# A change to a kernel

A Trainium2 kernel in raw Bass. Each change is traced through the code before it is run; then its result is given, and at the end why.

## The inputs

From the reference program:

~~~python
D_MODEL = 1024
BATCH = 1
SEQ = 1024
DEPTH = 1
N_META = 16
GRID_W = 64
HEAD_DIM = 64
N_Q_HEADS = 8
N_KV_HEADS = 2
GQA_GROUP = N_Q_HEADS // N_KV_HEADS
ATTN_WIDTH = N_Q_HEADS * HEAD_DIM
KV_WIDTH = N_KV_HEADS * HEAD_DIM
FOURIER_GROUPS = 8
FOURIER_GROUP_DIM = 64
FOURIER_WIDTH = FOURIER_GROUPS * FOURIER_GROUP_DIM
MIX_WIDTH = FOURIER_WIDTH + ATTN_WIDTH
IN_WIDTH = 2 * FOURIER_WIDTH + ATTN_WIDTH + 2 * KV_WIDTH + ATTN_WIDTH
SPLIT_POINTS = (FOURIER_WIDTH, 2 * FOURIER_WIDTH, 2 * FOURIER_WIDTH + ATTN_WIDTH,
                2 * FOURIER_WIDTH + ATTN_WIDTH + KV_WIDTH,
                2 * FOURIER_WIDTH + ATTN_WIDTH + 2 * KV_WIDTH)
Q_BLOCK = 128
ROPE_THETA = 10000.0
AXIS_ROT_DIM = HEAD_DIM // 2
AXIS_N_FREQ = AXIS_ROT_DIM // 2
EPS = 1e-6
PLE_DIM = 256
D_MIX = D_MODEL
RET_HEADS = 4
RET_HEAD_DIM = 128
RET_WIDTH = RET_HEADS * RET_HEAD_DIM
RET_CHUNK = 128
MLA_HEADS = 8
MLA_NOPE_DIM = 64
MLA_ROPE_DIM = 32
MLA_V_DIM = 64
MLA_Q_LORA = 384
def setup_inputs(seed=0):
    out = dict(first_inputs(seed))
    for name, value in second_inputs(seed + 1).items():
        if name != "x":
            out[name + "_2"] = value
    return out
def setup_inputs(seed=0):
    import zlib
    import numpy as np
    out = dict(_drawn_inputs(seed))
    spreads = {}
    factors = {'b_fmix': 3.725,
     'q_norm_g': 8.0,
     'k_norm_g': 8.0,
     'mla_q_norm_2': 7.703,
     'mla_kv_norm_2': 5.123,
     'ple_norm_2': 3.581,
     'b_ple_gate_2': 8.0,
     'ret_gn_w_2': 8.0}
    for name, (base, spread) in spreads.items():
        noise = np.random.default_rng([zlib.crc32(name.encode()), seed]).standard_normal(out[name].shape)
        drawn = base * np.exp(spread * noise) if base else spread * noise
        out[name] = __import__('jax').numpy.asarray(drawn.astype(out[name].dtype))
    for name, factor in factors.items():
        out[name] = (out[name] * factor).astype(out[name].dtype)
    return out
~~~

## The kernel

This version passes the check below. Parts that the changes do not touch are left out, as marked.

~~~python
from contextlib import ExitStack
import numpy as np
import concourse.bass as bass
from concourse import mybir
F32 = mybir.dt.float32
F32R = mybir.dt.float32r
BF16 = mybir.dt.bfloat16
I32 = mybir.dt.int32
ALU = mybir.AluOpType
ACT = mybir.ActivationFunctionType
AX = mybir.AxisListType
P = 128
# ... lines 13 to 16 left out
KT = D // P
# ... lines 18 to 26 left out
RH = 4
MH_ = 8
MQK = 96
HALF = 512
NSLAB = 18 + 8 + 4 * RH + 6 + MH_ + 8 + 6 * (DFF // 256) + 2 + 8
LOADS = []
def _stage(first, count, times=1):
    at = len(LOADS)
# ... lines 35 to 37 left out
S_OUT1 = _stage(18, 8, 2)
S_RET = _stage(26, 4 * RH)
S_LORA = _stage(42, 6)
S_MLA = _stage(48, MH_)
S_OUT2 = _stage(56, 8, 2)
S_FFN = _stage(64, 4, 2)
_stage(68, 6 * (DFF // 256) - 4)
S_PLEP = _stage(130, 2)
S_PLEG = _stage(132, 8)
NLOAD = len(LOADS)
# ... lines 48 to 58 left out
        self.sem, self.step, self.value, self.at, self.counted = sem, step, 0, {}, False
    def up(self, *names):
        self.value += self.step
        for n in names:
            assert not self.counted or self.at[n] == self.value, n
            self.at[n] = self.value
        return self.sem, self.step
    def on(self, name):
        return self.sem, self.at[name] if self.counted else self.at.get(name, self.step)
# ... lines 68 to 70 left out
    def then_inc(self, sem, by):
        return self
    def wait_ge(self, sem, value):
        return self
# ... lines 75 to 78 left out
def two_block_kernel(nc, xT, pT, pos, slabs, cols, squares, rope1, dft, wf, cd, outT):
    with ExitStack() as ctx:
        base = 16512
        top = 207 * 1024
        def at(name, shape, dt, kb):
            size = int(np.prod(shape[1:])) * (2 if dt == BF16 else 4)
            assert int(kb * 1024) + size <= top, (name, kb, size)
            return nc.alloc_sbuf_tensor_at(name, shape, dt, offset=base + int(kb * 1024))
# ... lines 87 to 91 left out
        RAW = at("wraw", [P, 2, 1024], F32, 0)
        WH = [at(f"wh{j}", [P, 1024], F32R, 8 + 4 * j) for j in range(2)]
        WL = [at(f"wl{j}", [P, 1024], F32R, 16 + 4 * j) for j in range(2)]
        COLS = at("cols", [P, NCOL], F32, 24)
        SQC = at("sqc", [P, 4, P], F32, 24.5)
# ... lines 97 to 138 left out
        MH = at("mh", [P, KT, T], F32R, 27)
        ML = at("ml", [P, KT, T], F32R, 59)
        H = at("h", [P, KT, T], F32, 92)
# ... lines 142 to 149 left out
        N1 = [at(f"n1{j}", [P, T], F32, 199 + 4 * j) for j in range(2)]
# ... lines 151 to 175 left out
        LTH = at("lth", [P, 8, HALF], F32R, 108)
        LTL = at("ltl", [P, 8, HALF], F32R, 172)
# ... lines 178 to 181 left out
        MOT = at("mot", [P, HALF], F32, 200)
        CMB = at("cmb", [P, 2, P], BF16, 202)
        CMF = at("cmf", [P, 1, P], F32, 203)
        O2 = at("o2", [P, KT, T], F32, 172)
        SQ4 = at("sq4", [P, 4, HALF], F32, 140)
        N2 = [at(f"n2{j}", [P, T], F32, 124 + 4 * j) for j in range(2)]
        ACC3 = at("acc3", [P, T], F32, 132)
        RS2 = at("rs2", [P, T], F32, 136)
        HBH = [at(f"hbh{j}", [P, 2, T], F32R, 124 + 16 * j) for j in range(2)]
# ... lines 191 to 202 left out
        PS = [ctx.enter_context(nc.psum_tensor(f"ps{n}", [P, 2, HALF], F32)) for n in "abcd"]
        A, B, C, Dp = range(4)
        MUL, ADD, SUB, MAX = ALU.mult, ALU.add, ALU.subtract, ALU.max
        psum = signal("psum_written")
        acted = signal("act_written")
        vec = signal("dve_written")
        pooled = signal("pool_written")
        raw = [signal(f"slab_landed{j}", 16) for j in range(2)]
# ... lines 211 to 217 left out
        def col(name, j=0, lo=0, hi=P):
            return COLS[lo:hi, COL[name] + j:COL[name] + j + 1]
        def halves(p):
            return [(PS[p][:, 0, :], 0, HALF), (PS[p][:, 1, :], HALF, HALF)]
# ... lines 222 to 228 left out
        def pieces(p, m):
# ... lines 230 to 241 stand in the diff
                        e.wait_ge(*hi(kt))
                    if pas == 1 and lo is not None:
                        e.wait_ge(*lo(kt))
                    for o, c0, cn in outs:
                        t = e.matmul(o, lhsT=lw, rhs=xx(kt, c0, cn), start=n == 0, stop=n == total - 1,
                                     skip_group_check=True)
                    n += 1
            t.then_inc(*(psum.up(name, ("used", s)) if used else psum.up(name)))
        def split(e, s):
            j = s % 2
            e.wait_ge(*raw[j].on(s))
            if s >= 2:
                e.wait_ge(*psum.on(("used", s - 2)))
            e.tensor_tensor(WH[j][:, :], RAW[:, j, :], ONE[:, 0:1].to_broadcast([P, 1024]), MUL
# ... lines 256 to 261 stand in the diff
                rows = P if c < 8 else META
                t = e.matmul(PS[pair][0:rows, bank, c * w:c * w + w], lhsT=tile[:, c * P:c * P + rows], rhs=rhs,
                             start=first and c == 0, stop=last, skip_group_check=True)
            t.then_inc(*psum.up(name))
        def token_root(e, pair, n, w, name, meta=False, off=0):
            o = 18 * off
            t = e.activation(TOK[:, o:o + 8 * w], PS[pair][:, 0, 0:8 * w], ACT.Sqrt, scale=1.0 / n, bias=col("eps"))
            if meta:
                m = slice(o + 8 * w, o + 9 * w)
                t = e.activation(TOK[0:META, m], PS[pair][0:META, 0, 8 * w:9 * w], ACT.Sqrt, scale=1.0 / n,
# ... lines 272 to 287 left out
        def spread(e, pair, rb, name, meta=None):
# ... lines 289 to 293 left out
        def place_all(e, pair, src, name, meta=None):
# ... lines 295 to 301 left out
        def half(x, h):
            return x[:, h * HALF:h * HALF + HALF]
        def mine4(x, h):
            return x[:, 4 * h:4 * h + 4]
        def half_sums(e, pair, tile, h, name, first=True, last=True):
# ... lines 307 to 322 left out
        def low_on_pool(m):
            return m in (2, 5)
        def xh(kt, c, n):
            return XH[:, kt, c:c + n]
        def xl(kt, c, n):
# ... lines 328 to 400 left out
        def pe_f_in(e):
            for j in range(4):
# ... lines 403 to 406 left out
                project(e, S_IN1 + j, full, xh, xl, thirds(*((A, C), (B, Dp))[j % 2]), ("f_in", j),
                        hi=lambda kt: acted.on(("x high", kt)), lo=x_low)
# ... lines 409 to 425 left out
        def act_head_norm(e, j):
            pair = norm_pair[j]
# ... lines 428 to 433 left out
        def pe_head_norm(e, j):
            pair = norm_pair[j]
# ... lines 436 to 445 left out
        def dve_turn(e, j):
# ... lines 447 to 454 left out
            for q4 in range(4):
                lo, src = 32 * q4, 32 * (q4 ^ 1)
# ... lines 457 to 462 left out
        def dve_head_norm(e, j):
            pair, out = norm_pair[j], K1 if j == 0 else Q1[:, j - 1, :]
# ... lines 465 to 878 left out
        def dve_angles(e, inv, pi, ang, kround, red, name):
# ... lines 880 to 883 left out
            e.tensor_scalar(kround, kround, MAGIC, None, SUB).then_inc(*vec.up((name, 2)))
# ... lines 885 to 900 left out
        def pe_out1(e):
            for n in range(16):
# ... lines 903 to 905 left out
                project(e, S_OUT1 + n, full, mh, ml, [(quarter(n), h * HALF, HALF)], ("out1", n),
                        hi=lambda kt: acted.on(("mix1", "high", kt, h)), lo=lambda kt: vec.on(("mix1", "low", kt, h)))
                if n == 8:
                    pe_h_sums(e, 0)
                if n == 9:
                    pe_h_spread(e, 0)
            for h in range(2):
                for j, (pair, name) in enumerate(((A, "rk"), (B, "rv"))):
# ... lines 914 to 923 stand in the diff
            half_sums(e, C, ACC1, h, ("h sums1", h))
            half_sums(e, Dp, ACC2, h, ("h sums2", h))
# ... lines 926 to 929 left out
        def act_out1(e):
            e.wait_ge(*vec.on(("gated", NG - 1)))
            for m in range(KT):
                load(e, f"h{m}", H[:, m, :], xT[m][:, 0:T])
            load(e, "pos", PI[:, :], pos.broadcast_to((P, T)))
            act_split_half(e, GT, 0, "mix1")
# ... lines 936 to 941 stand in the diff
                dst = half(ACC1, h) if m == 0 else half(RS1, n % 2)
                e.activation(dst, half(H[:, m, :], h), ACT.Square).then_inc(*acted.up(("h1 sq", n)))
# ... lines 944 to 949 left out
                        act_n2(e, m, 0)
# ... lines 951 to 959 stand in the diff
        def act_h_roots(e, h):
# ... lines 961 to 965 left out
        def act_n2(e, m, h):
            e.wait_ge(*vec.on(("n2", m, h)))
# ... lines 968 to 974 stand in the diff
            for n in range(16):
                h, m = divmod(n, 8)
# ... lines 977 to 982 stand in the diff
                if n == 3:
# ... lines 984 to 999 left out
                e.wait_ge(*acted.on(("h1 sq", n)))
                if m == 0:
                    e.tensor_scalar(half(ACC2, h), half(ACC1, h), GSQ[:, 0:1], None, MUL).then_inc(*vec.up(("acc1", n)))
                else:
                    e.wait_ge(*vec.on(("acc1", n - 1)))
# ... lines 1005 to 1017 stand in the diff
            r1, r12 = mine4(R1, h), mine4(R12, h)
# ... lines 1019 to 1028 left out
        def dve_n2(e, m, h):
            if m >= 2:
                e.wait_ge(*n2_low(m - 2, h))
            e.scalar_tensor_tensor(out=half(N1[m % 2], h), in0=half(H[:, m, :], h), scalar=GG[:, m:m + 1],
                                   in1=PS[Dp][:, h, :], op0=MUL, op1=MUL).then_inc(*vec.up(("n2", m, h)))
        def dve_n2_low(e, m, h):
            e.wait_ge(*acted.on(("n2 high", m, h)))
            e.tensor_tensor(half(ML[:, m, :], h), half(N1[m % 2], h), half(MH[:, m, :], h), SUB
                            ).then_inc(*vec.up(("n2 low", m, h)))
        def dve_hn(e, m, h):
# ... lines 1039 to 1050 stand in the diff
            return x[:, n * CH:n * CH + CH]
        def place(pair, n):
            return PS[pair][:, n // 4, (n % 4) * CH:(n % 4) * CH + CH]
        def chunks(x):
            return x.rearrange("p (n c) -> p n c", c=CH)
        def pe_retention(e, h):
            s = S_RET + 4 * h
            if h >= 1:
                e.wait_ge(*vec.on(("ret out", h - 1)))
                project(e, s, full, mh, ml, halves(A), ("rk", h))
                e.wait_ge(*vec.on(("rg", h - 1)))
                project(e, s + 1, full, mh, ml, halves(B), ("rv", h))
# ... lines 1063 to 1073 left out
            if h == 0:
                e.wait_ge(*vec.on(("n2", KT - 1, 1)))
# ... lines 1076 to 1102 left out
        def act_retention(e, h):
            e.wait_ge(*psum.on(("rk", h)))
            if h == 0:
                e.wait_ge(*vec.on(("n2 low", KT - 1, 1)))
# ... lines 1107 to 1117 stand in the diff
            if h == 0:
                e.wait_ge(*landed[f"spill{KT - 1}"].on("all"))
# ... lines 1120 to 1125 stand in the diff
            e.tensor_tensor(dst[0:64, :], RRAW[64:128, :], SIN2[64:128, :], MUL)
            e.tensor_tensor(dst[64:128, :], RRAW[0:64, :], SIN2[0:64, :], MUL).then_inc(*vec.up((name + " crossed", h)))
            e.wait_ge(*vec.on((name + " crossed", h)))
            e.tensor_tensor(dst[:, :], dst[:, :], RT1[:, :], ADD).then_inc(*vec.up((name, h)))
        def dve_retention(e, h):
            if h >= 1:
                e.wait_ge(*psum.on(("ret out", h - 1)))
            else:
# ... lines 1134 to 1146 stand in the diff
            e.tensor_tensor(chunks(RRAW[:, :]), chunks(RQ[:, :]), RX[:, h, :].unsqueeze(1).to_broadcast([P, NCH, CH]), MUL)
# ... lines 1148 to 1153 left out
            for n in range(NCH - 1):
                e.wait_ge(*vec.on(("state", h, n)))
                e.scalar_tensor_tensor(out=chunk(RV, n + 1), in0=chunk(RV, n), scalar=col("gch", h), in1=place(C, n),
                                       op0=MUL, op1=ADD
# ... lines 1158 to 1161 left out
        def pe_latents(e):
            for n in range(6):
# ... lines 1164 to 1182 left out
                if 1 <= n < 5:
                    e.wait_ge(*acted.on(("gn sq", n - 1)))
# ... lines 1185 to 1189 left out
                if n == 4:
                    e.wait_ge(*vec.on("q sq sum"))
                    e.wait_ge(*vec.on(("gn mean", 3)))
                    token_sums(e, C, LSQ[0], SQC[:, 1, 0:1], 1, "q sums")
            e.wait_ge(*vec.on("kv sq sum"))
            e.wait_ge(*vec.on(("gn scaled", 3)))
            token_sums(e, Dp, LSQ[3], SQC[:, 1, 0:1], 1, "kv sums")
# ... lines 1197 to 1200 left out
        def act_latents(e):
            e.wait_ge(*vec.on(("ret out", RH - 1)))
# ... lines 1203 to 1208 stand in the diff
                    e.activation(LSQ[n][:, :], both(p), ACT.Square).then_inc(*acted.up(("lora", n)))
                else:
                    e.activation(KRR[:, :], both(p), ACT.Copy).then_inc(*acted.up(("lora", n)))
                if n < 4:
                    e.wait_ge(*vec.on(("gn mean", n)))
                    if n >= 2:
                        e.wait_ge(*psum.on(("gn sums", n - 2)))
                    e.activation(GS[n % 2][:, :], MX[:, n, :], ACT.Square).then_inc(*acted.up(("gn sq", n)))
                if 1 <= n < 5:
                    e.wait_ge(*psum.on(("gn sums", n - 1)))
# ... lines 1219 to 1223 left out
                if n == 4:
                    e.wait_ge(*psum.on("q sums"))
                    token_root(e, C, 3 * P, 1, "q root", off=1)
            e.wait_ge(*psum.on("kv sums"))
# ... lines 1228 to 1233 left out
            for j in range(2):
                e.activation(QKS[j][2][64:96, :], KRR[64:96, :], ACT.Copy).then_inc(*acted.up(("kr high", j)))
            e.wait_ge(*vec.on("kr low"))
            load(e, "mask", CMF[:, :, :], squares[4:5].rearrange("n p c -> p n c"))
        def dve_head_mean(e, n):
            e.wait_ge(*psum.on(("gn mean", n)))
            e.tensor_tensor(MX[:, n, :], MX[:, n, :], both(C), SUB).then_inc(*vec.up(("gn mean", n)))
# ... lines 1241 to 1246 left out
                                   ).then_inc(*vec.up(("gn out", n)))
# ... lines 1248 to 1253 stand in the diff
                    dve_head_mean(e, n)
# ... lines 1255 to 1263 left out
                if n == 4:
                    e.wait_ge(*acted.on(("lora", 2)))
                    e.tensor_tensor(LSQ[0][:, :], LSQ[0][:, :], LSQ[1][:, :], ADD).then_inc(*vec.up("q sq two"))
                    e.wait_ge(*vec.on("q sq two"))
                    e.tensor_tensor(LSQ[0][:, :], LSQ[0][:, :], LSQ[2][:, :], ADD).then_inc(*vec.up("q sq sum"))
# ... lines 1269 to 1271 left out
            e.tensor_tensor(LSQ[3][:, :], LSQ[3][:, :], LSQ[4][:, :], ADD).then_inc(*vec.up("kv sq sum"))
            e.wait_ge(*acted.on("kv root"))
            token_reciprocal(e, 1, "kv rstd", off=2)
            e.wait_ge(*psum.on(("gn sums", 3)))
            for lo, cnt, name, pair, spr in ((0, 3, "mla_q", C, "q spread"), (3, 2, "mla_kv", Dp, "kv spread")):
                e.wait_ge(*psum.on(spr))
                for m in range(cnt + 1):
                    if m < cnt:
                        if lo + m >= 2:
                            e.wait_ge(*vec.on(("lat low", lo + m - 2)))
                        if lo:
                            e.wait_ge(*vec.on(("lat low", lo - 1)))
# ... lines 1284 to 1466 left out
        def act_mla_out(e, U):
# ... lines 1468 to 1472 left out
            e.activation(MOT[mine, :], PS[Dp][rest, 1, :], ACT.Copy).then_inc(*acted.up(("mout", U)))
# ... lines 1474 to 1479 left out
        def pe_mla(e):
# ... lines 1481 to 1484 left out
            for U in range(NM2 + LAG):
# ... lines 1486 to 1490 left out
                if w < 4 and h + 1 < MH_:
# ... lines 1492 to 1494 left out
                if w == 5 and h + 1 < MH_:
                    pe_mla_values(e, h + 1)
        def act_mla(e):
            for n in range(4):
                act_mla_projected(e, 0, n)
# ... lines 1500 to 1505 stand in the diff
                    act_mla_parts(e, b)
                if U < NM2:
                    act_mla_exps(e, U)
                if w < 4 and h + 1 < MH_:
# ... lines 1510 to 1512 left out
                if w == 4 and h + 1 < MH_:
                    act_key_parts(e, h + 1)
# ... lines 1515 to 1526 stand in the diff
                    dve_mla_maxima(e, U)
# ... lines 1528 to 1533 left out
                if w == 3 and h + 1 < MH_:
                    dve_query_products(e, h + 1)
                if w == 4 and h + 1 < MH_:
                    dve_query_turned(e, h + 1)
                    dve_key_parts(e, h + 1)
# ... lines 1539 to 1550 stand in the diff
            for n in range(16):
# ... lines 1552 to 1556 left out
                project(e, S_OUT2 + n, full, mh, ml, [(quarter(n), h * HALF, HALF)], ("out2", n),
                        hi=lambda kt: acted.on(("mix2", "high", kt, h)), lo=lambda kt: vec.on(("mix2", "low", kt, h)))
                if n == 8:
                    pe_o2_sums(e, 0)
                if n == 9:
                    pe_o2_spread(e, 0)
                if n == 12:
                    pe_h2_sums(e, 0)
                if n == 13:
                    pe_h2_spread(e, 0)
        def pe_o2_sums(e, h):
            e.wait_ge(*vec.on(("acc3", 8 * h + 7)))
            half_sums(e, C, ACC3, h, ("o2 sums", h))
# ... lines 1570 to 1572 left out
        def pe_h2_sums(e, h):
            for m in range(0, KT, 2):
                e.wait_ge(*vec.on(("h2 pair", m, h)))
                for c in range(4):
                    t = e.matmul(PS[Dp][:, h, c:c + 1], lhsT=SQ4[:, m % 4, c * P:c * P + P], rhs=SQC[:, 1, 0:1],
                                 start=m == 0 and c == 0, stop=m == KT - 2, skip_group_check=True)
                t.then_inc(*psum.up(("h2 sums", m, h)))
        def pe_h2_spread(e, h):
            e.wait_ge(*vec.on(("h2 rstd", h)))
            half_spread(e, Dp, R3, h, ("h2 spread", h))
        def act_out2(e):
            e.wait_ge(*vec.on(("mout", NM2 - 1)))
            for m in range(KT):
                load(e, f"h2{m}", H[:, m, :], hs[m])
            act_split_half(e, MX, 0, "mix2")
# ... lines 1588 to 1593 stand in the diff
                e.activation(half(RS2, n % 2) if m else half(ACC3, h), quarter(n), ACT.Square
                             ).then_inc(*acted.up(("o2 sq", n)))
# ... lines 1596 to 1602 left out
                    act_n3(e, m, 0)
# ... lines 1604 to 1612 stand in the diff
        def act_h2_square(e, m, h):
            e.wait_ge(*vec.on(("h2", m, h)))
            if m >= 4:
                e.wait_ge(*psum.on(("h2 sums", (m - 4) // 2 * 2, h)))
            e.activation(SQ4[:, m % 4, :], half(H[:, m, :], h), ACT.Square).then_inc(*acted.up(("h2 sq", m, h)))
        def act_h2_root(e, h):
            e.wait_ge(*psum.on(("h2 sums", KT - 2, h)))
            e.activation(mine4(R3, h), PS[Dp][:, h, 0:4], ACT.Sqrt, scale=1.0 / D, bias=col("eps")
                         ).then_inc(*acted.up(("h2 root", h)))
        def act_n3(e, m, h):
            e.wait_ge(*vec.on(("n3", m, h)))
            e.activation(half(MH[:, m, :], h), half(N2[m % 2], h), ACT.Copy).then_inc(*acted.up(("n3 high", m, h)))
        def dve_out2(e):
            dve_split_half(e, MX, 0, "mix2")
            dve_split_half(e, MX, 1, "mix2")
            for n in range(16):
                h, m = divmod(n, 8)
                e.wait_ge(*acted.on(("o2 sq", n)))
                e.tensor_scalar(half(O2[:, m, :], h), quarter(n), 1.0, None, MUL).then_inc(*vec.up(("o2", n)))
                if m:
# ... lines 1633 to 1638 stand in the diff
                    dve_h2(e, m, 0)
# ... lines 1640 to 1644 left out
                    dve_n3(e, m, 0)
# ... lines 1646 to 1655 stand in the diff
        def dve_h2(e, m, h):
            e.wait_ge(*psum.on(("o2 spread", h)))
            o, x = half(O2[:, m, :], h), half(H[:, m, :], h)
            e.scalar_tensor_tensor(out=o, in0=o, scalar=col("post_mix", m), in1=PS[C][:, h, :], op0=MUL, op1=MUL
                                   ).then_inc(*vec.up(("o2 normed", m, h)))
            e.wait_ge(*landed[f"h2{m}"].on("all"))
            e.wait_ge(*vec.on(("o2 normed", m, h)))
            e.tensor_tensor(x, x, o, ADD).then_inc(*vec.up(("h2", m, h)))
            if m % 2 == 0 and m:
                dve_pair(e, m - 2, h)
        def dve_h2_rstd(e, h):
            e.wait_ge(*acted.on(("h2 root", h)))
            half_reciprocal(e, R3, h, ("h2 rstd", h))
        def dve_n3(e, m, h):
            if m < KT:
                e.wait_ge(*psum.on(("h2 spread", h)))
                if m >= 2:
                    e.wait_ge(*vec.on(("n3 low", m - 2, h)))
                e.scalar_tensor_tensor(out=half(N2[m % 2], h), in0=half(H[:, m, :], h), scalar=col("pre_ffn", m),
                                       in1=PS[Dp][:, h, :], op0=MUL, op1=MUL).then_inc(*vec.up(("n3", m, h)))
            if m >= 1:
                e.wait_ge(*acted.on(("n3 high", m - 1, h)))
                e.tensor_tensor(half(ML[:, m - 1, :], h), half(N2[(m - 1) % 2], h), half(MH[:, m - 1, :], h), SUB
                                ).then_inc(*vec.up(("n3 low", m - 1, h)))
        def dve_pair(e, m, h):
            e.wait_ge(*acted.on(("h2 sq", m + 1, h)))
            e.tensor_tensor(SQ4[:, m % 4, :], SQ4[:, m % 4, :], SQ4[:, m % 4 + 1, :], ADD).then_inc(*vec.up(("h2 pair", m, h)))
        NCK = DFF // 256
        def s_up(c):
            return S_FFN + 6 * c + 2
        def s_down(c):
            return S_FFN + (6 * c + 12 if c < NCK - 1 else 6 * c + 8)
        def pe_up(e, c):
            for m in range(2):
# ... lines 1690 to 1692 left out
                project(e, s_up(c) + 2 * m, full, mh, ml, halves(pg), ("gate2", c, m))
                if c >= 2:
# ... lines 1695 to 1700 stand in the diff
                        e.wait_ge(*vec.on(("o2", 12 + 2 * j + h)))
                    else:
# ... lines 1703 to 1716 stand in the diff
                e.wait_ge(*psum.on(("gate2", c, m)))
                if c == 0:
                    e.wait_ge(*vec.on(("n3 low", KT - 1, 1)))
# ... lines 1720 to 1725 left out
                e.activation(HBH[c % 2][:, m, :], HF[m][:, :], ACT.Copy).then_inc(*acted.up(("hidden high", c, m)))
# ... lines 1727 to 1795 left out
        def pe_end(e):
            for m in range(8):
# ... lines 1798 to 1802 left out
                project(e, S_PLEP + m // 4, [(2 * (m % 4), 0), (2 * (m % 4) + 1, 1)],
                        lambda kt, c, n: PH[:, kt, c:c + n], lambda kt, c, n: PL[:, kt, c:c + n], halves(p), ("ple", m),
                        hi=lambda kt: acted.on(("p high", kt)), lo=lambda kt: vec.on(("p low2", kt)), used=m % 4 == 3)
# ... lines 1806 to 1809 left out
            for n in range(16):
# ... lines 1811 to 1817 left out
                project(e, S_PLEG + m, full, lambda kt, c, n: GH[:, kt, c:c + n], lambda kt, c, n: GL[:, kt, c:c + n],
                        [(PS[m % 3][:, h, :], h * HALF, HALF)], ("ple gate", m, h),
                        hi=lambda kt: acted.on(("h3 high", kt, h)), lo=lambda kt: vec.on(("h3 low", kt, h)), used=h == 1)
                if n == 0:
                    e.wait_ge(*pooled.on(("e sum", KT - 1)))
# ... lines 1823 to 1826 left out
        def act_end(e):
            e.wait_ge(*psum.on(("up2", NCK - 1, 1)))
            load(e, "p", PR[:, :, :], pT.rearrange("a p t -> p a t"))
            for n in range(16):
# ... lines 1831 to 1836 left out
                e.activation(half(TH[0], n % 2) if m else half(HF[0], h), half(FA[:, m, :], h), ACT.Square
                             ).then_inc(*acted.up(("f sq", n)))
                if n in (3, 4):
                    e.wait_ge(*landed["p"].on("all"))
                    e.wait_ge(*psum.on(("down", NCK - 2, 7)))
# ... lines 1842 to 1848 stand in the diff
                e.activation(EB[:, m, :], both(m % 2), ACT.Copy).then_inc(*acted.up(("eb", m)))
# ... lines 1850 to 1857 stand in the diff
                    e.wait_ge(*pooled.on(("e sum", m - 2)))
                e.wait_ge(*acted.on(("eb", m)))
                e.activation((E2[m % 2] if m else HF[1])[:, :], EB[:, m, :], ACT.Square).then_inc(*acted.up(("e sq", m)))
            e.wait_ge(*psum.on("e sums"))
# ... lines 1862 to 1867 stand in the diff
                if m >= 4:
# ... lines 1869 to 1874 left out
        def act_store(e, n):
            m, h = 4 * (n // 8) + 2 * (n // 4 % 2) + n % 2, n // 2 % 2
            e.wait_ge(*vec.on(("out", "all", m, h)))
            e.dma_start(half(outT[m], h), half(H[:, m, :], h)).then_inc(*stored.up(n))
        def act_f_root(e, h):
            e.wait_ge(*psum.on(("f sums", h)))
            half_root(e, C, R2, h, ("f root", h))
        def act_h3(e, m, h):
            e.wait_ge(*vec.on(("h3", m, h)))
            e.activation(half(GH[:, m, :], h), half(H[:, m, :], h), ACT.Copy).then_inc(*acted.up(("h3 high", m, h)))
        def dve_h3(e, m, h):
            if m < KT:
# ... lines 1887 to 1891 left out
                e.tensor_tensor(x, x, f, ADD).then_inc(*vec.up(("h3", m, h)))
# ... lines 1893 to 1896 left out
        def dve_end(e):
            e.tensor_scalar(TINY[:, 40:48], COLS[:, COL["b_ple"]:COL["b_ple"] + 8], 0.5, None, MUL).then_inc(*vec.up("b half"))
            for n in range(16):
# ... lines 1900 to 1902 left out
                e.tensor_tensor(f, f, quarter(n), ADD).then_inc(*vec.up(("fa last", n)))
# ... lines 1904 to 1907 left out
                if n in (3, 4):
                    e.wait_ge(*acted.on(("p high", n - 3)))
                    e.tensor_tensor(PL[:, n - 3, :], PR[:, n - 3, :], PH[:, n - 3, :], SUB
# ... lines 1911 to 1922 stand in the diff
            for n in range(16):
                m, h = 4 * (n // 8) + 2 * (n // 4 % 2) + n % 2, n // 2 % 2
                if n % 4 == 0:
                    for x in range(m, m + 2):
# ... lines 1927 to 1932 stand in the diff
                                       ).then_inc(*vec.up(("out", "gated", m, h)))
                e.wait_ge(*vec.on(("out", "gated", m, h)))
                e.scalar_tensor_tensor(out=x, in0=o, scalar=0.5, in1=x, op0=MUL, op1=ADD
                                       ).then_inc(*vec.up(("out", "all", m, h)))
        def dve_f_sum(e, n):
            h = n // 8
            e.wait_ge(*acted.on(("f sq", n)))
            if n % 8 >= 2:
                e.wait_ge(*vec.on(("f sum", n - 1)))
            e.tensor_tensor(half(HF[0], h), half(HF[0], h), half(TH[0], n % 2), ADD).then_inc(*vec.up(("f sum", n)))
# ... lines 1943 to 1945 left out
        def pool_end(e):
            for m in range(1, 8):
                e.wait_ge(*acted.on(("e sq", m)))
                if m >= 2:
                    e.wait_ge(*pooled.on(("e sum", m - 1)))
                e.tensor_tensor(HF[1][:, :], HF[1][:, :], E2[m % 2][:, :], ADD).then_inc(*pooled.up(("e sum", m)))
        def sync_program(e):
            load(e, "cols", COLS[:, :], cols)
            for kt in range(KT):
# ... lines 1955 to 1961 stand in the diff
            pool_norm1(e)
# ... lines 1963 to 1979 stand in the diff
            pe_heads(e)
# ... lines 1981 to 2057 left out
def shape_constants():
    sq = np.zeros((13, P, P), np.float64)
    sq[0] = np.eye(P)
    sq[1] = 1.0
    sq[2, :64, :64] = sq[2, 64:, 64:] = 1.0
    sq[3] = 1.0 / P
    j = np.arange(P)
    sq[4] = np.where(j[None, :] > j[:, None], -1e30, 0.0)
# ... lines 2066 to 2090 left out
    half = np.repeat([1.0, -1.0], 64)
    sgn_mla = np.ones(P)
    sgn_mla[96:112] = -1.0
    vec = {"zeta": zeta, "gch": gch, "inv_ret": inv_ret[:, None], "inv_mla": inv_mla[:, None],
           "sgn_ret": half[:, None], "sgn_mla": sgn_mla[:, None], "eps": np.full((P, 1), EPS),
           "halfpi": np.full((P, 1), np.pi / 2)}
# ... lines 2097 to 2142 left out
def kernel(**inputs):
# ... lines 2144 to 2146 left out
    sq, rope1, dft, cd, vec = shape_constants()
# ... lines 2148 to 2173 left out
~~~

## The check

Each version is built for the chip and then run in the instruction-level simulator with its race detector on. The run must end, and the outputs must be finite and agree with the reference within bounds. A version can fail by a data race, a semaphore race, a deadlock, NaN or inf, wrong values, a read of memory that it has not written, or a refusal by the build. The simulator fills memory that was never written with NaN and refuses most reads of bytes that still belong to an earlier tile.

## Change 1, to the kernel above

~~~diff
--- before.py
+++ after.py
@@ -230,12 +230,18 @@
             (a, _, _), (b, _, _), (c, _, _) = thirds(p, m)
             return [(0, 352, a), (352, 352, b), (704, T - 704, c[:, 0:T - 704]), (T, META, c[:, T - 704:L - 704])]
         full = [(kt, kt) for kt in range(KT)]
-        def project(e, s, blocks, xh, xl, outs, name, hi=None, lo=None, m=P, used=True):
+        def on_vector(s):
+            return S_OUT1 + 2 <= s < S_FFN + 8 or s >= S_PLEP
+        def split_done(s):
+            return (vec if on_vector(s) else pooled).on(("split", s))
+        def project(e, s, blocks, xh, xl, outs, name, hi=None, lo=None, m=P, used=True, between=None):
             j = s % 2
-            e.wait_ge(*pooled.on(("split", s)))
+            e.wait_ge(*split_done(s))
             total = 3 * len(blocks)
             n = 0
             for blk, kt in blocks:
+                if between and kt in between:
+                    between[kt]()
                 wh, wl = WH[j][:, blk * P:blk * P + m], WL[j][:, blk * P:blk * P + m]
                 for pas, (lw, xx) in enumerate(((wh, xh), (wh, xl), (wl, xh))):
                     if pas == 0 and hi is not None:
@@ -256,6 +262,15 @@
                             ).then_inc(*pooled.up(("high", s)))
             e.wait_ge(*pooled.on(("high", s)))
             e.tensor_tensor(WL[j][:, :], RAW[:, j, :], WH[j][:, :], SUB).then_inc(*pooled.up(("split", s)))
+        def act_split(e, s):
+            j = s % 2
+            e.wait_ge(*raw[j].on(s))
+            e.wait_ge(*psum.on(("used", s - 2)))
+            e.activation(WH[j][:, :], RAW[:, j, :], ACT.Copy).then_inc(*acted.up(("high", s)))
+        def dve_split(e, s):
+            j = s % 2
+            e.wait_ge(*acted.on(("high", s)))
+            e.tensor_tensor(WL[j][:, :], RAW[:, j, :], WH[j][:, :], SUB).then_inc(*vec.up(("split", s)))
         def token_sums(e, pair, tile, rhs, w, name, meta=False, bank=0, first=True, last=True):
             n = 9 if meta else 8
             for c in range(n):
@@ -914,10 +929,9 @@
                     e.wait_ge(*vec.on(("h1", 12 + 2 * j + h)))
                     project(e, S_RET + j, full, mh, ml, [(PS[pair][:, h, :], h * HALF, HALF)],
                             (name, 0) if h else (name, "first half"), hi=lambda kt: acted.on(("n2 high", kt, h)),
-                            lo=lambda kt: n2_low(kt, h), used=h == 1)
+                            lo=lambda kt: n2_low(kt, h), used=h == 1,
+                            between={4: lambda: pe_h_sums(e, 1)} if h == 0 and j == 0 else None)
                     if h == 0 and j == 0:
-                        pe_h_sums(e, 1)
-                    if h == 0 and j == 1:
                         pe_h_spread(e, 1)
         def pe_h_sums(e, h):
             e.wait_ge(*vec.on(("acc1", 8 * h + 7)))
@@ -936,6 +950,7 @@
             act_split_half(e, GT, 1, "mix1")
             for n in range(16):
                 h, m = divmod(n, 8)
+                act_split(e, S_OUT1 + n + 2)
                 e.wait_ge(*vec.on(("h1", n)))
                 if m >= 3:
                     e.wait_ge(*vec.on(("acc1", n - 2)))
@@ -951,9 +966,10 @@
             act_h_roots(e, 1)
             for m in range(KT):
                 act_n2(e, m, 1)
-            for m in range(KT):
-                e.wait_ge(*n2_low(m, 1))
+            act_split(e, S_RET + 2)
+            e.wait_ge(*n2_low(KT - 1, 1))
             load(e, "rx", RX[:, :, :], squares[5:13].rearrange("n p c -> p n c"))
+        def act_spill(e):
             for m in range(KT):
                 e.wait_ge(*vec.on(("hn", m, 1)))
                 load(e, f"spill{m}", hs[m], H[:, m, :])
@@ -968,7 +984,7 @@
             e.activation(half(MH[:, m, :], h), half(N1[m % 2], h), ACT.Copy).then_inc(*acted.up(("n2 high", m, h)))
         R1, R12 = TOK[:, 0:8], TOK[:, 8:16]
         def n2_low(m, h):
-            return (pooled if h == 1 and low_on_pool(m) else vec).on(("n2 low", m, h))
+            return vec.on(("n2 low", m, h))
         def dve_out1(e):
             dve_split_half(e, GT, 0, "mix1")
             dve_split_half(e, GT, 1, "mix1")
@@ -977,6 +993,8 @@
                 e.wait_ge(*psum.on(("out1", n)))
                 e.wait_ge(*landed[f"h{m}"].on("all"))
                 e.tensor_tensor(half(H[:, m, :], h), half(H[:, m, :], h), quarter(n), ADD).then_inc(*vec.up(("h1", n)))
+                if n < 15:
+                    dve_split(e, S_OUT1 + n + 2)
                 if n == 2:
                     e.wait_ge(*landed["pos"].on("all"))
                     dve_angles(e, "inv_ret", PI[:, :], ANG[:, :], KR_[:, :], RED[:, :], "ret")
@@ -1005,13 +1023,15 @@
                     e.tensor_tensor(half(ACC1, h), half(ACC1, h), half(RS1, n % 2), ADD)
                     e.scalar_tensor_tensor(out=half(ACC2, h), in0=half(RS1, n % 2), scalar=GSQ[:, m:m + 1],
                                            in1=half(ACC2, h), op0=MUL, op1=ADD).then_inc(*vec.up(("acc1", n)))
+            dve_split(e, S_RET + 1)
             dve_h_roots(e, 1)
             e.wait_ge(*psum.on(("r1 spread", 1)))
             for m in range(KT + 1):
                 if m < KT:
                     dve_n2(e, m, 1)
-                if m >= 1 and not low_on_pool(m - 1):
+                if m >= 1:
                     dve_n2_low(e, m - 1, 1)
+            dve_split(e, S_RET + 2)
             for m in range(KT):
                 dve_hn(e, m, 1)
         def dve_h_roots(e, h):
@@ -1039,12 +1059,6 @@
             x = half(H[:, m, :], h)
             e.scalar_tensor_tensor(out=x, in0=x, scalar=col("final_g", m), in1=PS[C][:, h, :], op0=MUL, op1=MUL
                                    ).then_inc(*vec.up(("hn", m, h)))
-        def pool_out1(e):
-            for m in range(KT):
-                if low_on_pool(m):
-                    e.wait_ge(*acted.on(("n2 high", m, 1)))
-                    e.tensor_tensor(half(ML[:, m, :], 1), half(N1[m % 2], 1), half(MH[:, m, :], 1), SUB
-                                    ).then_inc(*pooled.up(("n2 low", m, 1)))
         hs = nc.dram_tensor("residual", (KT, P, T), F32, kind="Internal").ap()
         ret_scale = CH ** -0.5
         def chunk(x, n):
@@ -1107,11 +1121,17 @@
             else:
                 e.wait_ge(*psum.on(("ret out", h - 1)))
             e.activation(RRAW[:, :], both(A), ACT.Copy, scale=ret_scale).then_inc(*acted.up(("rk in", h)))
+            if h:
+                act_split(e, S_RET + 4 * h + 2)
             e.wait_ge(*psum.on(("rv", h)))
             e.activation(RV[:, :], both(B), ACT.Copy).then_inc(*acted.up(("rv in", h)))
+            act_split(e, S_RET + 4 * h + 3)
+            if h == 0:
+                act_spill(e)
             e.wait_ge(*psum.on(("rq", h)))
             e.wait_ge(*vec.on(("rk crossed", h)))
             e.activation(RRAW[:, :], both(A), ACT.Copy).then_inc(*acted.up(("rq in", h)))
+            act_split(e, S_RET + 4 * h + 4)
             e.wait_ge(*psum.on(("rv turned", h)))
             e.activation(flat(RVN), both(Dp), ACT.Copy).then_inc(*acted.up(("rvn", h)))
             e.wait_ge(*psum.on(("rg", h)))
@@ -1120,6 +1140,7 @@
             else:
                 e.wait_ge(*vec.on(("rg", h - 1)))
             e.activation(RTH[:, :], both(B), ACT.Tanh, scale=0.5).then_inc(*acted.up(("rg", h)))
+            act_split(e, S_RET + 4 * h + 5)
         def dve_turn2(e, dst, h, name):
             e.wait_ge(*acted.on((name + " in", h)))
             e.tensor_tensor(RT1[:, :], RRAW[:, :], COS2[:, :], MUL)
@@ -1134,13 +1155,18 @@
                 e.wait_ge(*vec.on(("ret", "table")))
                 e.wait_ge(*n2_low(KT - 1, 1))
             dve_turn2(e, RK, h, "rk")
+            if h:
+                dve_split(e, S_RET + 4 * h + 2)
+            dve_split(e, S_RET + 4 * h + 3)
             e.wait_ge(*vec.on(("rk", h)))
             dve_turn2(e, RQ, h, "rq")
+            dve_split(e, S_RET + 4 * h + 4)
             e.wait_ge(*psum.on(("rk turned", h)))
             e.tensor_scalar(flat(RKN), both(C), col("zeta", h), None, MUL).then_inc(*vec.up(("rkn", h)))
             e.wait_ge(*acted.on(("rg", h)))
             e.scalar_tensor_tensor(out=GR[:, h, :], in0=RTH[:, :], scalar=1.0, in1=both(B), op0=ADD, op1=MUL
                                    ).then_inc(*vec.up(("rg", h)))
+            dve_split(e, S_RET + 4 * h + 5)
             e.wait_ge(*vec.on(("rq", h)))
             if h == 0:
                 e.wait_ge(*landed["rx"].on("all"))
@@ -1203,6 +1229,7 @@
             load(e, "pos2", PI2[:, :], pos.broadcast_to((P, T)))
             for n in range(6):
                 p = (A, B)[n % 2]
+                act_split(e, S_LORA + n + 2)
                 e.wait_ge(*psum.on(("lora", n)))
                 if n < 5:
                     e.activation(CQR[:, n, :], both(p), ACT.Copy)
@@ -1248,6 +1275,7 @@
         def dve_latents(e):
             mla = [TAB[n][:, :] for n in range(3)]
             for n in range(6):
+                dve_split(e, S_LORA + n + 2)
                 if n >= 2:
                     dve_head_scaled(e, n - 2)
                 if n < 4:
@@ -1500,6 +1528,7 @@
             act_key_parts(e, 0)
             act_query_parts(e, 0)
             act_mla_values(e, 0)
+            act_split(e, S_MLA + 2)
             for U in range(NM2 + LAG):
                 b, h, w = U - LAG, U // 8, U % 8
                 if b >= 0:
@@ -1515,12 +1544,15 @@
                 if w == 5 and h + 1 < MH_:
                     act_query_parts(e, h + 1)
                     act_mla_values(e, h + 1)
+                if w == 6 and h + 1 < MH_:
+                    act_split(e, S_MLA + h + 3)
         def dve_mla(e):
             dve_query_products(e, 0)
             dve_query_turned(e, 0)
             dve_key_parts(e, 0)
             dve_query_parts(e, 0)
             dve_mla_values(e, 0)
+            dve_split(e, S_MLA + 2)
             for U in range(NM2 + LAG):
                 b, h, w = U - LAG, U // 8, U % 8
                 if U < NM2:
@@ -1539,12 +1571,10 @@
                 if w == 5 and h + 1 < MH_:
                     dve_query_parts(e, h + 1)
                     dve_mla_values(e, h + 1)
+                if w == 6 and h + 1 < MH_:
+                    dve_split(e, S_MLA + h + 3)
         def pool_mla(e):
-            split(e, S_MLA)
-            split(e, S_MLA + 1)
             for U in range(NM2):
-                if U % 8 == 3 and U // 8 + 2 < MH_:
-                    split(e, S_MLA + U // 8 + 2)
                 pool_mla_norms(e, U)
         R2, R3 = TOK[:, 0:8], TOK[:, 8:16]
         def pe_out2(e):
@@ -1588,6 +1618,7 @@
             act_split_half(e, MX, 1, "mix2")
             for n in range(16):
                 h, m = divmod(n, 8)
+                act_split(e, S_OUT2 + n + 2)
                 e.wait_ge(*psum.on(("out2", n)))
                 if m >= 3:
                     e.wait_ge(*vec.on(("acc3", n - 2)))
@@ -1604,9 +1635,16 @@
             act_o2_root(e, 1)
             for m in range(KT):
                 act_h2_square(e, m, 1)
+                if m in (1, 5):
+                    act_split(e, S_FFN + 2 + m // 4)
+            act_split(e, S_FFN + 4)
             act_h2_root(e, 1)
             for m in range(KT):
                 act_n3(e, m, 1)
+                if m == 3:
+                    act_split(e, S_FFN + 5)
+            act_split(e, S_FFN + 6)
+            act_split(e, S_FFN + 7)
         def act_o2_root(e, h):
             e.wait_ge(*psum.on(("o2 sums", h)))
             half_root(e, C, R2, h, ("o2 root", h))
@@ -1633,6 +1671,7 @@
                     if m >= 2:
                         e.wait_ge(*vec.on(("acc3", n - 1)))
                     e.tensor_tensor(half(ACC3, h), half(ACC3, h), half(RS2, n % 2), ADD).then_inc(*vec.up(("acc3", n)))
+                dve_split(e, S_OUT2 + n + 2)
                 if n == 8:
                     dve_o2_rstd(e, 0)
                 for m in {9: range(0, 3), 10: range(3, 6), 11: range(6, 8)}.get(n, ()):
@@ -1646,10 +1685,17 @@
             dve_o2_rstd(e, 1)
             for m in range(KT):
                 dve_h2(e, m, 1)
+                if m in (1, 5):
+                    dve_split(e, S_FFN + 2 + m // 4)
             dve_pair(e, KT - 2, 1)
+            dve_split(e, S_FFN + 4)
             dve_h2_rstd(e, 1)
             for m in range(KT + 1):
                 dve_n3(e, m, 1)
+                if m == 4:
+                    dve_split(e, S_FFN + 5)
+            dve_split(e, S_FFN + 6)
+            dve_split(e, S_FFN + 7)
         def dve_o2_rstd(e, h):
             e.wait_ge(*acted.on(("o2 root", h)))
             half_reciprocal(e, R2, h, ("o2 rstd", h))
@@ -1695,6 +1741,8 @@
                     e.wait_ge(*vec.on(("fa", c - 2, 4 + pu)))
                 project(e, s_up(c) + 2 * m + 1, full, mh, ml, halves(pu), ("up2", c, m))
         def pe_up_first(e):
+            chains = [{4: lambda: pe_o2_sums(e, 1)}, None, None,
+                      {4: lambda: pe_h2_sums(e, 1), 7: lambda: pe_h2_spread(e, 1)}]
             for h in range(2):
                 for j, (pair, name) in enumerate(((A, "gate2"), (B, "up2"), (C, "gate2"), (Dp, "up2"))):
                     if j < 2:
@@ -1703,14 +1751,10 @@
                         e.wait_ge(*vec.on(("o2 normed" if j == 2 else "n3", KT - 1, h)))
                     project(e, S_FFN + 4 * h + j, full, mh, ml, [(PS[pair][:, h, :], h * HALF, HALF)],
                             (name, 0, j // 2) if h else (name, "first half", j // 2),
-                            hi=lambda kt: acted.on(("n3 high", kt, h)), lo=lambda kt: vec.on(("n3 low", kt, h)))
+                            hi=lambda kt: acted.on(("n3 high", kt, h)), lo=lambda kt: vec.on(("n3 low", kt, h)),
+                            between=chains[j] if h == 0 else None)
                     if h == 0 and j == 0:
-                        pe_o2_sums(e, 1)
-                    if h == 0 and j == 1:
                         pe_o2_spread(e, 1)
-                    if h == 0 and j == 3:
-                        pe_h2_sums(e, 1)
-                        pe_h2_spread(e, 1)
         def act_up(e, c):
             for m in range(2):
                 pg = (A, C)[m]
@@ -1842,7 +1886,11 @@
                     e.activation(PH[:, n - 3, :], PR[:, n - 3, :], ACT.Copy).then_inc(*acted.up(("p high", n - 3)))
                 if n == 9:
                     act_f_root(e, 0)
+                if n in (12, 15):
+                    act_split(e, S_PLEP + n // 15)
             for m in range(8):
+                if m == 4:
+                    act_split(e, S_PLEG)
                 e.wait_ge(*psum.on(("ple", m)))
                 if m == 6:
                     e.wait_ge(*vec.on(("p low2", 1)))
@@ -1850,8 +1898,10 @@
                 if m == 1:
                     act_f_root(e, 1)
                 act_h3(e, m, 0)
+            act_split(e, S_PLEG + 1)
             for m in range(KT):
                 act_h3(e, m, 1)
+            for m in range(KT):
                 if m == 0:
                     e.wait_ge(*vec.on(("hidden low", NCK - 1, 1)))
                 if m >= 3:
@@ -1862,6 +1912,8 @@
             e.activation(R3, PS[Dp][:, 0, 0:8], ACT.Sqrt, scale=1.0 / D, bias=col("eps")).then_inc(*acted.up("e root"))
             for n in range(16):
                 m, h = 4 * (n // 8) + 2 * (n // 4 % 2) + n % 2, n // 2 % 2
+                if h == 1 and m + 2 < KT:
+                    act_split(e, S_PLEG + m + 2)
                 e.wait_ge(*psum.on(("ple gate", m, h)))
                 if n == 0:
                     e.wait_ge(*vec.on("b half"))
@@ -1911,12 +1963,17 @@
                                     ).then_inc(*vec.up(("p low2", n - 3)))
                 if n == 10:
                     dve_f_rstd(e, 0)
+                if n in (12, 15):
+                    dve_split(e, S_PLEP + n // 15)
             for m in range(KT + 1):
                 if m == 3:
                     dve_f_rstd(e, 1)
                 dve_h3(e, m, 0)
+            dve_split(e, S_PLEG)
             for m in range(KT + 1):
                 dve_h3(e, m, 1)
+                if m == 3:
+                    dve_split(e, S_PLEG + 1)
             e.wait_ge(*acted.on("e root"))
             e.reciprocal(R3, R3).then_inc(*vec.up("e rstd"))
             e.wait_ge(*psum.on("e spread"))
@@ -1927,6 +1984,8 @@
                         e.scalar_tensor_tensor(out=EB[:, x, :], in0=EB[:, x, :], scalar=col("ple_norm", x), in1=both(Dp),
                                                op0=MUL, op1=MUL).then_inc(*vec.up(("e", x)))
                 o, x = half(OB[m % 4], h), half(H[:, m, :], h)
+                if h == 1 and m + 2 < KT:
+                    dve_split(e, S_PLEG + m + 2)
                 e.wait_ge(*acted.on(("ple gate", m, h)))
                 e.wait_ge(*vec.on(("e", m)))
                 e.scalar_tensor_tensor(out=o, in0=o, scalar=1.0, in1=half(EB[:, m, :], h), op0=ADD, op1=MUL
@@ -1955,7 +2014,7 @@
                 load(e, f"x{kt}", X[:, kt, :], xT[kt])
             for s, slab in enumerate(LOADS):
                 if s >= 2:
-                    e.wait_ge(*pooled.on(("split", s - 2)))
+                    e.wait_ge(*split_done(s - 2))
                 e.dma_start(RAW[:, s % 2, :], slabs[slab]).then_inc(*raw[s % 2].up(s))
             e.wait_ge(*stored.on(15))
         def pool_program(e):
@@ -1963,17 +2022,10 @@
             for s in range(2, S_OUT1 + 2):
                 split(e, s)
             pool_attention(e)
-            for s in range(S_OUT1 + 2, S_RET + 2):
-                split(e, s)
-            pool_out1(e)
-            for s in range(S_RET + 2, S_MLA):
-                split(e, s)
             pool_mla(e)
-            for s in range(S_OUT2, S_PLEG + 2):
+            for s in range(S_FFN + 8, S_PLEP):
                 split(e, s)
             pool_end(e)
-            for s in range(S_PLEG + 2, NLOAD):
-                split(e, s)
         def tensor_program(e):
             pe_norm1(e)
             pe_f_in(e)
~~~

### Trace

1. The hunks, in order.
   - `project` gains `between` and waits on `split_done(s)`, which is `vec` or `pooled` by slab number.
   - New `act_split` (RAW to WH on ACT, `acted` "high") and `dve_split` (RAW minus WH to WL, `vec` "split").
   - `pe_out1`: `pe_h_sums(e, 1)` moves inside the S_RET project at kt 4, and the spread moves earlier.
   - `act_out1`/`dve_out1`: splits S_OUT1+2 to S_RET+2. The Pool "n2 low" moves to DVE, and the spill becomes `act_spill`.
   - Retention: splits S_RET+3 to S_LORA+1, with the spill inside `act_retention(0)`.
   - Latents: S_LORA+2 to S_MLA+1. MLA: S_MLA+2 to S_OUT2+1.
   - `act_out2`/`dve_out2`: S_OUT2+2 to S_FFN+7. `pe_up_first`: the sums move inside projects.
   - `act_end`/`dve_end`: S_PLEP to the end. Sync and Pool lists are adjusted.

2. Slab numbers, from the `_stage` calls: S_OUT1=18 (16 loads), S_RET=34, S_LORA=50, S_MLA=56, S_OUT2=64 (16 loads), S_FFN=80 (8 loads, to 87). The next stage has 6·11−4=62 loads, 88..149, since 130−68=62. S_PLEP=150, S_PLEG=152, NLOAD=160. `on_vector` is true for 20..87 and 150..159. Pool splits 0..19 and 88..149. The two sets meet without gap.

3. Does every vector slab get both halves? ACT: `S_OUT1 + n + 2` gives 20..35, then 36. Retention h=0 gives 37, 38, 39; h=1 gives 40..43; h=3 gives 48..51. Latents give 52..57. MLA gives 58, then 59..65 for h=0..6. Out2 gives 66..81, then 82..87. The end gives 150, 151, 152, 153 and 154..159. DVE has the same list, with `if n < 15` leaving 35 to the line after the loop. Coverage is complete and in order.

4. Are the buffers of a slab ordered? `act_split` waits `raw[j].on(s)` and `("used", s - 2)`. PE had waited for split s−2 before that use, so the earlier read of WH by DVE or Pool is covered. `dve_split` waits "high" s. Sync reloads RAW after `split_done(s - 2)`, which follows both readers. This closes, including the handovers at 20, 88 and 150. The operands are SBUF only, legal for ACT and DVE.

5. Out1 waits. ACT at n waits `("used", 18+n)`, the same increment as `("out1", n)`. PE project n+2 needs `dve_split(20+n)`, issued right after `("h1", n)`. At n=15 ACT has issued high 35; DVE splits 35 after acc1 15. PE's project of 34 needs split 34 from DVE n=14, and inside it `pe_h_sums(e, 1)` needs `("acc1", 15)`, before DVE's split of 35. C and Dp bank 1 are separate from the A bank 0 being accumulated, so the zero regions differ. No cycle.

6. Could the later spill let ACT overwrite H? RRAW and RV are now written before `("hn", m, 1)` is awaited. RRAW and RV were already written with no wait for the spill to land, so they were not protected by it before; their addresses are left out. RTH still waits for `spill7`. ACT reads A and B, while hn reads C. `act_spill` needs hn, which DVE issues after `dve_split(36)`, whose high is already issued by ACT. No cycle is seen.

7. Retention, h=1: `act_split(40)` follows rk (used 38), `act_split(41)` follows rv (used 39). DVE splits both after its RK turn, and rq then uses 40. Last trip, h=3: 50 follows used 48 and 51 follows used 49. Closed by these matching uses. Latents: `act_split(52+n)` waits for lora n, as the next line does. The printed DVE order satisfies "q sq sum" after split 56, and split 57 follows q sums. The other waits there are left out.

8. MLA: at w=6 of head h, `S_MLA+h+3` waits used S_MLA+h+1, and PE issued head h+1's values at w=5. At h=6 that is 65 waiting for 63. Consistent.

9. Out2 loop: n=0 handles 66 after used 64, n=8 handles 74, n=15 handles 81. `dve_split` sits before the h2 work of the same trip, so the split wait of PE project n needs only the early part of DVE trip n−2. No cycle in the printed lines.

10. After the out2 loop, h=1. ACT runs
   `act_h2_square(e, m, 1)` then `if m in (1, 5): act_split(e, S_FFN + 2 + m // 4)`.
   So m=0, 1, then split 82, then m=2, 3, 4, 5, then split 83. PE runs j=0 (slab 80, with `pe_o2_sums(e, 1)` at kt 4), the spread, j=1 (slab 81), j=2 (slab 82), j=3 (slab 83). Split 82 waits used 80, which PE gives at the end of j=0: satisfied. Project 82 then runs.

11. Does the square at m=4 get its wait? `act_h2_square` has `if m >= 4: e.wait_ge(*psum.on(("h2 sums", (m - 4) // 2 * 2, h)))`, that is `("h2 sums", 0, 1)`. SQ4 has four slots, so this is the slot reuse. The producer is `pe_h2_sums(e, 1)`, which the change removes from after the j==3 project and places in `chains[3]` at kt 4. It is thus called inside `project(e, S_FFN + 3, ...)`. The first line of that project is `e.wait_ge(*split_done(s))` with s=83, and `on_vector(83)` holds, so it waits for `vec` `("split", 83)`.

12. Who gives split 83? `dve_split(e, 83)`, after `dve_h2(5, 1)`, waits `acted.on(("high", 83))`. Only `act_split(e, 83)` raises that, and ACT issues it after the squares of m=4 and m=5. The Trainium skill's PSUM page calls ScalarE's queue strict FIFO, so nothing passes the blocked square. The chain is: ACT square 4 waits PE sums 0; PE is held at project 83's first wait; that waits for DVE split 83; that waits for ACT high 83, behind square 4.

13. Can another increment release it? `psum` is raised by PE in its order, and the count for `("h2 sums", 0, 1)` lies inside project 83, beyond everything PE has done. The h=0 sums at n=12 are earlier counts. Pool's list is `range(S_FFN + 8, S_PLEP)`, so Pool never splits 83. The cycle is closed on every schedule. In the earlier version Pool split 83 independently of the squares, which is why that dependence did not exist.

14. Remaining places: splits 84..87 wait used 82..85, all behind the block. At the end, `act_split` 150 waits used 148 and 152 waits used 150 (after ple m=3, placed at m==4); these look consistent but are not reached.

15. Ranking: no earlier race or illegal operand was found; the cycle at slab 83 is certain. The forecast is a deadlock among ACT, PE and DVE in the first FFN projections.

Verdict before the run: it deadlocks (chance of passing: 3 in 100).

### Result

The version deadlocked.

~~~text
DeadlockException: Deadlock detected!
simulate(): machine quiescent with 8 timeline(s) still parked — deadlock:
  Core 0: DVE waits for ACT, ACT waits for PE, PE waits for DVE.
  Core 0: DVE is stuck at I-18324 (TensorTensor, kernel.py:273): act_written (Sem101) is 821 and must be >= 824. ACT I-2540 (Activation, kernel.py:1655) would add 1, but ACT is stuck at it; 140 more instructions would add to it.
  Core 0: ACT is stuck at I-2540 (Activation, kernel.py:1655): psum_written (Sem100) is 613 and must be >= 614. PE I-11241 (Matmult, kernel.py:1607) would add 1, but comes 16 instructions after I-11217, where PE is stuck; 175 more instructions would add to it.
  Core 0: PE is stuck at I-11217 (EventSemaphore, just before kernel.py:252): dve_written (Sem102) is 1246 and must be >= 1247. DVE I-18324 (TensorTensor, kernel.py:273) would add 1, but DVE is stuck at it; 307 more instructions would add to it.
  Core 0: PL is stuck at I-3361 (EventSemaphore, just before kernel.py:261): slab_landed0 (Sem104) is 688 and must be >= 720. SP I-390 (DMACopy, kernel.py:2018) would add 16, but comes 1 instruction after I-388, where SP is stuck; 36 more instructions would add to it.
  Core 0: SP is stuck at I-388 (DMACopy, kernel.py:2018): dve_written (Sem102) is 1246 and must be >= 1247. DVE I-18324 (TensorTensor, kernel.py:273) would add 1, but DVE is stuck at it; 307 more instructions would add to it.
~~~

## Trying a fix

Steps 10 to 13 found it. ACT stands at square 4 (`psum_written` 613 of 614), PE at project 83 (`dve_written` 1246 of 1247), and DVE waits for `act_written` 824 from 821: squares 4 and 5, then high 83. `act_split` 83 must precede square 4.

~~~diff
--- before.py
+++ after.py
@@ -1636,6 +1636,6 @@
             for m in range(KT):
                 act_h2_square(e, m, 1)
-                if m in (1, 5):
-                    act_split(e, S_FFN + 2 + m // 4)
+                if m in (1, 3):
+                    act_split(e, S_FFN + 2 + m // 3)
             act_split(e, S_FFN + 4)
             act_h2_root(e, 1)
~~~

High 83 now needs only slab 83 landed and used 81. DVE reaches split 83 with pairs 0 and 2, which need squares 1 and 3 only. PE enters project 83, its sums at kt 4 free squares 4 to 7, and split 84 precedes both root and reciprocal. `m // 3` still gives 82 and 83. The remaining risk is a race or a second cycle in the end section, which the run never reached, partly in left-out lines. Chance of passing: 85 in 100.

The patched version passed the check.

The run confirms that the ring at slab 83 is gone and that the rest completes; it was not run on a chip. The patch cures the fault and keeps all of the change. Squares 4 and 5 now stand behind high 83, which waits for used 81, but that adds no order: they wait for sums that PE gives only in project 83, after used 81 and after split 83. Calling `pe_h2_sums(e, 1)` in project 82 should also break the ring (not run). "`act_split` 83 must precede square 4" holds only while those sums come after project 83's first wait, inside that project or behind it. High 83 does not need "only" slab 83 landed and used 81: in ACT's queue it also stands behind squares 2 and 3.

## Why change 1 failed

The rule comes from the code: `SQ4` has four slots, so the h=1 squares of m=4 and m=5 wait for sums, and those sums may not stand behind a split that ACT issues after those squares. Before the change, Pool made split 83 without ACT, and that protected these lines.

A chip would hang too (not run): the Trainium skill's PSUM page makes ScalarE and VectorE queues strict FIFO and says matmuls start and complete in program order.

The trace in hindsight. The forecast of the trace was right, and steps 10 to 13 decided it; they hold. Steps 5 to 9 found no cycle up to the out2 loop; the run got past all of those places, and the patched version keeps them. Step 14's places were not reached by the failing version; the patched version completes them. Step 6 left the addresses of RRAW and RV open, and step 7 left the waits inside the latents to lines that are left out. The trace named no second fault, and the patched version met none.

To carry over. When weight splits move from an independent engine onto ACT and DVE, check every wait on PE that stands in front of a split in those queues: PE must be able to give its release before PE's first wait for that split.
